# A change to a kernel

A Trainium2 kernel in raw Bass. Each change is traced through the code before it is run; then its result is given, and at the end why.

## The inputs

From the reference program:

~~~python
D_MODEL = 1024
BATCH = 1
SEQ = 1024
DEPTH = 1
MIX_WIDTH = D_MODEL
PLE_DIM = 256
DA_WIDTH = MIX_WIDTH // 2
DA_HEADS = 4
DA_V_DIM = DA_WIDTH // DA_HEADS
DA_HEAD_DIM = DA_V_DIM // 2
ROT_DIM = DA_HEAD_DIM // 4
ROPE_THETA = 500000.0
Q_BLOCK = 128
HG_WIDTH = MIX_WIDTH - DA_WIDTH
HG_HEADS = 4
HG_KEY_DIM = HG_WIDTH // HG_HEADS
HG_VAL_DIM = HG_WIDTH // HG_HEADS
CHUNK = 64
D_FF = 2816
CONV_WIDTH = 3
EPS = 1e-6
IN_SPLIT_SIZES = (
    DA_HEADS * 2 * DA_HEAD_DIM,
    DA_HEADS * 2 * DA_HEAD_DIM,
    DA_HEADS * DA_V_DIM,
    HG_HEADS * HG_KEY_DIM,
    HG_HEADS * HG_KEY_DIM,
    HG_HEADS * HG_KEY_DIM,
    HG_HEADS * HG_VAL_DIM,
    HG_HEADS * HG_VAL_DIM,
)
IN_COLS = sum(IN_SPLIT_SIZES)
IN_SPLIT_POINTS = tuple(int(c) for c in np.cumsum(IN_SPLIT_SIZES)[:-1])
HEAD_DIM = 64
CONV_HEADS = 4
ATTN_HEADS = 8
SGU_HEADS = 4
CONV_W = CONV_HEADS * HEAD_DIM
ATTN_W = ATTN_HEADS * HEAD_DIM
SGU_W = SGU_HEADS * HEAD_DIM
D_MIX = CONV_W + ATTN_W + SGU_W
def setup_inputs(seed=0):
    out = dict(first_inputs(seed))
    for name, value in second_inputs(seed + 1).items():
        if name != "x":
            out[name + "_2"] = value
    return out
def setup_inputs(seed=0):
    import zlib
    import numpy as np
    out = dict(_drawn_inputs(seed))
    spreads = {}
    factors = {'lam_q1': 64.0,
     'hg_lb_gamma': 3.104,
     'ffn_conv_b': 5.149,
     'norm_ple_g': 6.537,
     'q_norm_g_2': 5.144,
     'k_norm_g_2': 7.132,
     'sgu_norm_g_2': 6.376,
     'sgu_b_2': 4.696,
     'norm3_g_2': 36.358}
    for name, (base, spread) in spreads.items():
        noise = np.random.default_rng([zlib.crc32(name.encode()), seed]).standard_normal(out[name].shape)
        drawn = base * np.exp(spread * noise) if base else spread * noise
        out[name] = jnp.asarray(drawn.astype(out[name].dtype))
    for name, factor in factors.items():
        out[name] = (out[name] * factor).astype(out[name].dtype)
    return out
~~~

## The kernel

This version passes the check below. Parts that the changes do not touch are left out, as marked.

~~~python
import itertools
from contextlib import ExitStack
import numpy as np
import concourse.bass as bass
from concourse import mybir
F32 = mybir.dt.float32
F32R = mybir.dt.float32r
I32 = mybir.dt.int32
ALU = mybir.AluOpType
ACT = mybir.ActivationFunctionType
AX_X = mybir.AxisListType.X
P = 128
T = 1024
HALF = 512
KT = 8
# ... lines 16 to 22 left out
HEADS = 4
LEVELS = 7
EPS = 1e-6
# ... lines 26 to 48 left out
U_OUTH = U_OUT + KT
U_PLE = U_OUTH + KT
U_SB = U_PLE + KT
U_CV = U_SB + 3 * HEADS
U_SV = U_CV + 3
U_CV1 = U_SV + 2
U_SU = U_CV1 + 3
U_OUT2 = U_SU + 2
U_PLE2 = U_OUT2 + KT
# ... lines 58 to 62 left out
N_PLE = N_FFN + 1
N_FIN = N_PLE + 1
N_1 = N_FIN + 1
N_QK = N_1 + 1
N_SG = N_QK + HEADS
# ... lines 68 to 75 stand in the diff
H_MIX, H_PLE, H_1, H_3 = range(0, 4 * KT, KT)
E_A22, E_S1, E_S3, E_A11, E_S2, E_A12, E_S4 = range(7)
B_OF = ("T4", "T1", "T3", "B11", "T2", "B21", "B22")
BANK = (0, 1, 2, 3, 4, 3, 4)
BANK_FIRST = (0, 4, 1, 6, 5, 6, 5)
# ... lines 81 to 104 left out
        self.slot = [(order if n < switch else late_order)[n % 4] for n in range(self.entries)]
        self.before = [max([m for m in range(n) if self.slot[m] == self.slot[n]], default=None)
                       for n in range(self.entries)]
# ... lines 108 to 130 left out
    before = 0 if ff is FF1 else FF1.n_pairs + 2 * FF1.groups
# ... lines 132 to 142 left out
def half_no(u, hf):
    return 2 * u + hf + 1
SEGS = [seg for j in range(KT) for seg in
        ([(j, HALF * (j // 4), P * (j % 4 + 1), True)] + ([(j, 0, HALF, False)] if j >= 4 else []))]
NSEG = len(SEGS)
def filling(u0, n, slots, nk=KT, first=0, end=None):
    steps = [(u, hf, k) for u in range(u0, u0 + n) for hf in range(2) for k in range(nk)][first:end]
    return [steps[i * len(steps) // slots:(i + 1) * len(steps) // slots] for i in range(slots)]
def finished(slot, nk=KT):
# ... lines 152 to 154 left out
def da_slots(h):
    if h + 1 < HEADS:
        return filling(*da_fill(h), 3 * KT + 3)
    steps = filling(*da_fill(h), 1)[0]
    return [[steps.pop(0) for _ in range(n)] for n in (1, 1, 0) + (1, 2, 1) * (KT - 1) + (1, 1, 0)]
def da_calm(u):
    h, n = divmod(u - U_DA - 6, 3)
# ... lines 162 to 166 left out
def hg_slots(h):
    steps = filling(*hg_fill(h), 1)[0]
    counts = (5, 6, 3, 3, 2, 3, 2, 4, 2, 1, 2, 1, 2, 3, 2, 2, 2, 3)
    slots = [[steps.pop(0) for _ in range(n)] for n in counts]
    return slots
def out_fill():
    return [[]] * 5 + filling(U_OUT, KT, 2 * LEVELS - 1, HEADS, 0, 51)
def out_bank(j, hf):
    return 6 + hf if j % 2 and j < 6 else hf
# ... lines 176 to 188 stand in the diff
        def at(name, cols, off, dt=F32, parts=P):
            shape = [parts, *cols] if isinstance(cols, tuple) else [parts, cols]
            return nc.alloc_sbuf_tensor_at(name, shape, dt, offset=SBUF_BASE + off)
        def sem(name):
            return ctx.enter_context(nc.semaphore(name))
        KB = 1024
        a_hi = at("a_hi", (KT, T), 0, F32R)
        a_lo = at("a_lo", (KT, T), 32 * KB, F32R)
# ... lines 197 to 200 left out
        w_raw = at("w_raw", (2, T), 160 * KB)
# ... lines 202 to 223 left out
        heads = (cst[:, 24:56], cst[:, 8:40])
# ... lines 225 to 273 left out
        sk = [at("sk_even", (2, T), S0), at("sk_odd", (2, T), 128 * KB)]
        sv = at("sv", T, S0 + 8 * KB)
        svt = at("svt", (KT, P), S0 + 12 * KB)
        sb = at("sb", (4, HALF), S0 + 16 * KB)
        sa = at("sa", (4, HALF), S0 + 24 * KB)
        srem = at("srem", (2, T + 8), S0 + 32 * KB)
# ... lines 280 to 285 stand in the diff
        cp = at("cp", T + 8, S0 + 12 * KB)
        gv = at("gv", (2, T), S0 + 20 * KB)
        gu = at("gu", (2, T), TMP)
        gvt = at("gvt", (2, KT, P), S0 + 48 * KB)
        gw = at("gw", (4, P), S0 + 32 * KB)
        gb = at("gb", (2, P), S0 + 34 * KB)
        gmask = at("gmask", P, S0 + 35 * KB)
        p_raw = [at(f"p_raw{k}", T, S0 + o * KB) for k, o in enumerate((32, 56))]
        e_hi = at("e_hi", (PT, T), S0 + 40 * KB, F32R)
        e_lo_ = [at(f"e_lo_{k}", T, S0 + o * KB, F32R) for k, o in enumerate((32, 56))]
# ... lines 296 to 300 left out
        class Operands:
            def __init__(self, name, places, hidden, squares):
                self.comb = [[at(f"{name}_comb{n}{j}", (4, HALF), pl[n] * KB, F32R) for n in range(2)]
                             for j, pl in enumerate(places)]
# ... lines 305 to 323 left out
        late_sq = [of1.square, of2.square]
        quarter = [w_raw[:, i // 2, i % 2 * HALF:(i % 2 + 1) * HALF] for i in range(4)]
# ... lines 326 to 329 left out
        uv_row = uv[:, :, :].rearrange("p a b -> p (a b)")
        conv = at("conv", T, TMP + 8256 + 4096)
        def ring(tile, r):
            return tile[:, r // 2, r % 2 * HALF:(r % 2 + 1) * HALF]
        ps = ctx.enter_context(nc.psum_tensor("ps", [P, 8, HALF], F32))
# ... lines 335 to 340 stand in the diff
        param_in = sem("param_in")
        w_in = [sem(f"w_in{s}") for s in range(2)]
        w_hi_done = sem("w_hi_done")
        w_split = sem("w_split")
        acc_full = sem("acc_full")
        acc_free = sem("acc_free")
        x_in = [sem(f"x_in{k}") for k in range(KT)]
        x_out = sem("x_out")
# ... lines 349 to 354 left out
        st_sum = sem("st_sum")
        st_var = sem("st_var")
        st_root = sem("st_root")
        st_inv = sem("st_inv")
# ... lines 359 to 364 stand in the diff
        act_step = sem("act_step")
        x_done = sem("x_done")
        xf_ready = sem("xf_ready")
        pos_in = sem("pos_in")
# ... lines 369 to 410 left out
        sq_qk = sem("sq_qk")
        z_mm = sem("z_mm")
        sb_done = sem("sb_done")
        sa_done = sem("sa_done")
# ... lines 415 to 417 left out
        swt_ready = sem("swt_ready")
        so_mm = sem("so_mm")
        so_out = sem("so_out")
# ... lines 421 to 456 left out
        sv_tr = sem("sv_tr")
        sv_ready = sem("sv_ready")
        qk2_ready = sem("qk2_ready")
# ... lines 460 to 468 left out
        def _(sp_):
            sp_.dma_start(vec[:, :], io["vec"]).then_inc(vec_in, 16)
            for k in range(KT):
                sp_.dma_start(x[:, k, :], io["x"][:, k, :]).then_inc(x_in[k], 16)
                if k < 2:
                    sp_.dma_start(w_raw[:, k, :], io["w_mix"][k]).then_inc(w_in[k], 16)
                elif k == 2:
                    sp_.dma_start(posi[:, :], io["pos"]).then_inc(pos_in, 16)
                    sp_.dma_start(cst[:, :], io["cst"]).then_inc(param_in, 16)
                    sp_.dma_start(ident[:, :], io["ident"]).then_inc(param_in, 16)
            sp_.dma_start(swapm[:, :], io["swap"]).then_inc(swap_in, 16)
            def load_mix(u):
                sp_.wait_ge(w_split, u - 1)
                sp_.dma_start(w_raw[:, u % 2, :], io["w_mix"][u]).then_inc(w_in[u % 2], 16)
# ... lines 483 to 511 left out
            def spread_factors(n):
                i = SPREAD.index(n)
                sp_.wait_ge(st_inv, n + 1)
# ... lines 515 to 532 left out
            def weights(name, u0, n, cols=(T, T), first=0, skip=0):
                src = io[name]
                def load(i, s, u):
                    sp_.wait_ge(w_split, u - 1)
                    sp_.dma_start(w_raw[:, s, 0:cols[s]],
                                  src[bass.ds(2 * i + s + skip, 1), :, 0:cols[s]].rearrange("u p n -> (u p) n")
                                  ).then_inc(w_in[s], 16)
                with sp_.Fori(first, n // 2, 1) as i:
                    for s in range(2):
                        load(i, s, u0 + 2 * i + s)
            def load_quarter(ff, name, q, i):
                n = ff.pair0 + q
                if q == 0 and i % 2 and ff.turn == 0:
                    sp_.wait_ge(w_split, U_OUT)
                elif q == 0:
                    sp_.wait_ge(w_split, (U_PLE, U_PLE2)[ff.turn] - 1 + i // 2)
# ... lines 549 to 567 left out
            for k in range(2 * KT):
                u = U_OUT + k
                sp_.wait_ge(w_split, u - 1)
                sp_.dma_start(w_raw[:, u % 2, 0:HALF], io["w_out"][k]).then_inc(w_in[u % 2], 16)
                if k == 0:
                    spread_factors(N_HG + HEADS - 2)
                if k == 1:
                    sp_.wait_ge(acc_full, half_no(U_OUT - 1, 1))
                    for j in range(KT):
                        sp_.dma_start(xpart[j][:, :], io["x"][:, KORD[j], :]).then_inc(x_in[j], 16)
                    load_quarter(FF1, "w_gu", 0, 3)
                    load_quarter(FF1, "w_gu", 0, 1)
            def load_chunk(ff, name, g, c):
# ... lines 581 to 590 left out
                src = io[name][g, :, c * HALF:(c + 1) * HALF]
                if c % 2:
                    sp_.dma_start(quarter[0], src).then_inc(quarter_in[0], 16)
                else:
                    sp_.dma_start(chunk[:, :], src).then_inc(chunk_in, 16)
# ... lines 596 to 605 left out
            def load_p(ff, name, k):
                sp_.wait_ge(f_full, ff.done(ff.n_pairs - 1, E_S1))
                sp_.dma_start(p_raw[k][:, :], io[name][:, k, :]).then_inc(p_in[k], 16)
            def feed_forward_weights(ff, first, second, p_name, emb_name, u0):
# ... lines 610 to 630 left out
                    load_chunk(ff, second, ff.groups - 1, c)
                for h in range(2):
                    load_emb(ff, emb_name, 1, h)
                for u in range(u0, u0 + 2):
                    sp_.wait_ge(e_lo, (ff.emb_entry(1, 1) if u > u0 else ff.down_entry(ff.groups - 1, 3)) + 1)
# ... lines 636 to 642 stand in the diff
            sp_.wait_ge(out_done, 16 * KT)
        @block.gpsimd
        def _(pool):
            pool.memset(der[:, DER["zero"]:DER["zero"] + 1], 0.0).then_inc(der_ready, 1)
            pool.wait_ge(der_ready, 1)
# ... lines 648 to 652 left out
            def split(u0, n, cols=(T, T)):
                def one_unit(u, s, turn, high_there, calm=None):
                    if not high_there:
                        if calm:
                            pool.wait_ge(w_ready, calm[0])
                        pool.wait_ge(w_in[s], 16 * (turn + 1))
                        pool.wait_ge(acc_full, half_no(u - 2, 1))
                        nc.gpsimd.tensor_tensor(w_hi[:, s, 0:cols[s]], w_raw[:, s, 0:cols[s]],
                                                zero.to_broadcast([P, cols[s]]), ALU.add).then_inc(w_hi_done, 1)
# ... lines 662 to 664 left out
                    nc.gpsimd.tensor_tensor(w_lo[:, s, 0:cols[s]], w_raw[:, s, 0:cols[s]],
                                            w_hi[:, s, 0:cols[s]].bitcast(F32), ALU.subtract).then_inc(w_split, 1)
# ... lines 667 to 685 left out
            def lows_and_sums(ff, u0, cols, q):
                for u in range(u0, u0 + KT):
                    s = u % 2
                    pool.wait_ge(w_hi_done, u + 1)
                    nc.gpsimd.tensor_tensor(w_lo[:, s, 0:cols], w_raw[:, s, 0:cols],
                                            w_hi[:, s, 0:cols].bitcast(F32), ALU.subtract).then_inc(w_split, 1)
# ... lines 692 to 700 left out
            def feed_forward(ff, q1, u0):
                tt = nc.gpsimd.tensor_tensor
                def unit_low(u):
                    pool.wait_ge(w_hi_done, u + 1)
                    tt(w_lo[:, u % 2, :], w_raw[:, u % 2, :], w_hi[:, u % 2, :].bitcast(F32),
                       ALU.subtract).then_inc(w_split, 1)
# ... lines 707 to 753 left out
            pool.wait_ge(w_split, U_OUT)
# ... lines 755 to 762 left out
        def _(pe):
            mm = nc.tensor.matmul
            def k_step(u, hf, k, s, hi, lo, nk, bank=None, free=None):
                bank = hf if bank is None else bank
                if k == 0 and hf == 0:
                    pe.wait_ge(w_split, u + 1)
                if k == 0 and free is not None:
                    pe.wait_ge(acc_free, free)
                elif k == 0 and bank == hf and not (isinstance(u, int) and half_no(u, hf) <= 2):
                    pe.wait_ge(acc_free, half_no(u, hf) - 2)
# ... lines 773 to 780 left out
            def gemm_half(u, hf, s, hi, lo, nk, wait_k=None, first=0, end=None):
                for k in range(first, nk if end is None else end):
                    if wait_k:
                        wait_k(k)
                    k_step(u, hf, k, s, hi, lo, nk)
            def fill(slot):
                for u, hf, k in slot:
                    k_step(u, hf, k, u % 2, a_hi, a_lo, KT)
            def fill_out(slot):
                for u, hf, k in slot:
# ... lines 791 to 796 left out
                    k_step(u, hf, k, u % 2, a_hi, a_lo, HEADS, out_bank(j, hf), free)
            def gated_half(u, hf, k):
                if k == 0 and hf == 0:
                    pe.wait_ge(w_split, u + 1)
                if k == 0:
                    pe.wait_ge(acc_free, half_no(u, hf) - (4 if u > U_OUTH else 2))
                bank = 2 * ((u - U_OUTH) % 2) + hf
                cols = slice(hf * HALF, hf * HALF + HALF)
                wh, wl = w_hi[:, u % 2, k * P:(k + 1) * P], w_lo[:, u % 2, k * P:(k + 1) * P]
                mm(ps[:, bank, :], wh, mg_hi[k][:, cols], start=(k == 0), stop=False)
                mm(ps[:, bank, :], wh, mg_lo[k][:, cols], start=False, stop=False)
                last = mm(ps[:, bank, :], wl, mg_hi[k][:, cols], start=False, stop=(k == HEADS - 1))
                if k == HEADS - 1:
                    last.then_inc(acc_full, 1)
            def gemm(u, s, hi, lo, nk, wait_k=None):
                gemm_half(u, 0, s, hi, lo, nk, wait_k)
                gemm_half(u, 1, s, hi, lo, nk)
            def gemm_loop(u0, n, hi, lo, nk, wait_k=None, first=0):
# ... lines 815 to 824 stand in the diff
                pe.wait_ge(st_inv, n + 1)
                for g, bank in enumerate((4, 2)):
                    for r in (0, 2, 1, 3):
                        rows_ = slice(64 * (r // 2), 64 * (r // 2) + 64)
                        for hh in range(2):
                            at_ = 32 * r + 16 * g + 8 * hh
                            last = mm(ps[64 * hh:64 * hh + 64, bank + r // 2, 256 * (r % 2):256 * (r % 2) + 256],
                                      ident[rows_, at_:at_ + 1].to_broadcast([64, 64]), hsm[rows_, :],
                                      start=True, stop=True)
                last.then_inc(st_bc, 1)
            def row_sums(src, first=0, more=False):
                for half, ones in enumerate((lower_rows, upper_rows)):
                    for r in range(4):
                        c = 2 * r + half
                        last = mm(ps[32 * r:32 * r + 32, 7, first:first + P], ones, src[:, c * P:(c + 1) * P],
                                  start=half == 0, stop=half == 1 and not more, skip_group_check=True)
                if more:
                    for r in range(4):
                        last = mm(ps[32 * r:32 * r + 32, 7, first:first + P], guard[:, 32 * r:32 * r + 32],
# ... lines 844 to 849 left out
            def row_bcast(n, bank, src=rsm):
                pe.wait_ge(st_inv, n + 1)
# ... lines 852 to 856 left out
                last.then_inc(st_bc, 1)
            def transposes(src, bank, done):
                for c in range(KT):
                    last = nc.tensor.transpose(ps[:, bank + c // 4, (c % 4) * P:(c % 4 + 1) * P],
                                               src[:, c * P:(c + 1) * P], ident[:, :])
                last.then_inc(done, 1)
# ... lines 863 to 872 left out
            def product(ff, of, q, i):
# ... lines 874 to 883 left out
                bank = (BANK if q else BANK_FIRST)[i]
# ... lines 885 to 887 left out
            def downward(ff, of, g):
                for c in range(4):
                    r = ff.place(ff.down_entry(g, c))
                    pe.wait_ge(e_lo, ff.down_entry(g, c) + 1)
                    for t in range(2):
                        for hf in range(2):
                            n = 2 * KT * (ff.group0 + g) + 4 * c + 2 * t + hf
                            bank = 5 + n % 3
# ... lines 896 to 936 left out
            def feed_forward(ff, of, u_last, n_stat, ss_count):
                t0 = 3 * KPAIR * ff.turn
                for first, end in ((0, 2), (2, 3), (3, 4)):
                    for i in range(4):
                        if first == 0:
                            pe.wait_ge(e_lo, ff.entry(0, i) + 1)
                            if i in (0, 2):
                                pe.wait_ge(acc_free, half_no(u_last - 1, i // 2))
# ... lines 945 to 1036 left out
            for h in range(HEADS):
                slots = da_slots(h)
# ... lines 1039 to 1067 left out
            for h in range(HEADS):
                u = U_HG + 5 * h
                slots = hg_slots(h) if h + 1 < HEADS else out_fill()
# ... lines 1071 to 1123 left out
                if h + 1 == HEADS:
                    pe.wait_ge(acc_free, half_no(U_OUT + 5, 1))
# ... lines 1126 to 1155 left out
            def embedding(n, q0, h0, u0, turn):
                gemm_half(u0, 0, 0, a_hi, a_lo, KT, lambda k: pe.wait_ge(h_lo, h0 + k + 1))
# ... lines 1158 to 1170 left out
                steps = [(0, 0), (0, 1), (1, 0), (1, 1)] + [(hf, k) for k in range(2, KT) for hf in range(2)]
# ... lines 1172 to 1199 left out
            pe.wait_ge(acc_free, half_no(U_SB, 1))
            row_bcast(N_FIN, 2, hsm[:, 0:P])
            def logits(p, n):
                j, k0, w, _ = SEGS[n]
                s = NSEG * p + n
                for hh in range(2):
                    if s >= 2:
                        pe.wait_ge(sa_done, 2 * (s - 2) + hh + 1)
                    r = slice(64 * hh, 64 * hh + 64)
                    mm(ps[:, 2 + 2 * (s % 2) + hh, 0:w], sk[p % 2][r, 0, j * P:(j + 1) * P],
                       sk[p % 2][r, 1, k0:k0 + w], start=True, stop=True).then_inc(z_mm, 1)
            def turn(p, n, hh):
                w = SEGS[n][2]
                s = NSEG * p + n
                pe.wait_ge(sw_ready, 2 * s + hh + 1)
                pe.wait_ge(swt_ready, 2 * s + hh)
# ... lines 1216 to 1219 left out
            def values(p, n):
                j, k0, w, masked = SEGS[n]
                s = NSEG * p + n
                if n == 0 and p or n == 4:
                    pe.wait_ge(so_out, 2 * p + n // 4)
                pe.wait_ge(swt_ready, 2 * s + 2)
                for b in range(w // P):
                    for hh in range(2):
                        r = slice(64 * hh, 64 * hh + 64)
                        last = mm(ps[r, 7, (j % 4) * P:(j % 4 + 1) * P], svt[:, k0 // P + b, r],
# ... lines 1230 to 1258 stand in the diff
                    if n == 1:
# ... lines 1260 to 1269 stand in the diff
            def gate_transposes(j, bank):
                pe.wait_ge(gn_ready, j + 1)
                transposes(gv[:, j, :], bank, g_tr)
            def gate_mix(j):
                pe.wait_ge(gt_ready, 2)
                if j:
                    pe.wait_ge(g_done, 2)
                for hh in range(2):
                    for c in range(KT):
                        last = mm(ps[:, 4 + 2 * hh + c // 4, (c % 4) * P:(c % 4 + 1) * P], gvt[:, j, c, :],
                                  gw[:, 2 * j + hh, :], start=True, stop=True)
                last.then_inc(gs_mm, 1)
            for j in range(2):
                gemm(U_SV + j, (U_SV + j) % 2, a_hi, a_lo, KT)
            proj(U_CV1, 0)
            pe.wait_ge(so_out, 2 * HEADS)
            pe.wait_ge(g_sq, 2)
            head_sums()
# ... lines 1288 to 1322 left out
        def _(dve):
            tt = nc.vector.tensor_tensor
            ts = nc.vector.tensor_scalar
            stt = nc.vector.scalar_tensor_tensor
            steps = [0]
            def step(ins):
                ins.then_inc(dve_step, 1)
                steps[0] += 1
                dve.wait_ge(dve_step, steps[0])
            def col(name, j=0, n=1):
                return vec[:, bass.ds(VEC[name] + j, n)]
            def dcol(name, j=0, n=1):
                return der[:, bass.ds(DER[name] + j, n)]
            def leave(u, dst, first=0, bank=0):
                for hf in range(2):
                    dve.wait_ge(acc_full, half_no(u, hf))
                    tt(dst[:, first + hf * HALF:first + (hf + 1) * HALF], ps[:, bank + hf, :],
                       rstd[:, hf * HALF:(hf + 1) * HALF], ALU.mult).then_inc(acc_free, 1)
            def leave_half(u, hf, dst, bank=None):
                dve.wait_ge(acc_full, half_no(u, hf))
                tt(dst[:, hf * HALF:(hf + 1) * HALF], ps[:, hf if bank is None else bank, :], rstd[:, hf * HALF:(hf + 1) * HALF],
                   ALU.mult).then_inc(acc_free, 1)
            def evict(slot, u0, dsts):
                for u, hf in finished(slot):
                    leave_half(u, hf, dsts[u - u0])
            def prep(q, k, gain, xk, h):
                dve.wait_ge(h_hi, h + k + 1)
                stt(a_lo[:, k, :], xk, gain, a_hi[:, k, :].bitcast(F32), ALU.mult,
                    ALU.subtract).then_inc(h_lo, 1)
                dve.wait_ge(sq_ready, q + k + 1)
# ... lines 1353 to 1363 stand in the diff
                dve.wait_ge(st_root, n + 1)
                nc.vector.reciprocal(rsm[:, :], rsm[:, :]).then_inc(st_inv, 1)
            def da_guard(h):
                if h:
                    dve.wait_ge(st_sum, N_DA + h)
                sums = dsum[:, h % 2, 0, :].rearrange("p (c o) -> p c o", o=1).to_broadcast([P, KT, 16])
                stt(guard[:, :].rearrange("p (c r) -> p c r", c=KT), sums, P * EPS, sums, ALU.mult,
                    ALU.mult).then_inc(guarded, 1)
            def da_inverse(h):
                dve.wait_ge(st_sum, N_DA + h + 1)
                ts(rsm[:, :], ps[:, 7, 0:P], 1.0 / P, None, ALU.mult).then_inc(st_var, 1)
            def da_root(h):
                dve.wait_ge(st_root, N_DA + h + 1)
                nc.vector.reciprocal(rsm[:, :], rsm[:, :]).then_inc(st_inv, 1)
            def table(n, off):
                a, w, dst = ang[:, 0:64], ang2[:, 0:64], turn_[n][:, :]
                step(ts(w, a, float(np.float32(1.0 / TWO_PI)), off, ALU.mult, ALU.add))
                step(ts(w, w, MAGIC, None, ALU.add))
                step(ts(w, w, MAGIC, None, ALU.subtract))
# ... lines 1383 to 1386 left out
                ts(dst, dst, -3.1415925, None, ALU.max).then_inc(ang_ready, 1)
# ... lines 1388 to 1392 left out
            def products():
# ... lines 1394 to 1397 left out
                tt(dcol("lamp", 1), col("lam", 2), col("lam", 3), ALU.mult).then_inc(lam_ready, 1)
                step(tt(dcol("lb", 0, 8), col("gamma0", 0, 8), col("gamma1", 0, 8), ALU.max))
                step(tt(dcol("g0", 0, 8), col("gamma0", 0, 8), dcol("lb", 0, 8), ALU.subtract))
                tt(dcol("g1", 0, 8), col("gamma1", 0, 8), dcol("lb", 0, 8), ALU.subtract).then_inc(g_ready, 1)
# ... lines 1402 to 1435 left out
            def row_max(h, qt, m):
# ... lines 1437 to 1441 left out
                ts(rows[:, m, 1:2], rows[:, m, 0:1], -0.125, None, ALU.mult).then_inc(max_ready, 1)
# ... lines 1443 to 1486 left out
            for h in range(HEADS):
                u_next = da_fill(h)[0]
                slots = da_slots(h)
                if h + 1 < HEADS:
                    next_ = [dq[(h + 1) % 2][:, 0, :], dv[:, :], dq[h % 2][:, 1, :] if h + 2 < HEADS else hq[0][:, :]]
                else:
                    next_ = [hz[0][0][:, :], hz[0][1][:, :]]
# ... lines 1494 to 1550 left out
            for h in range(HEADS):
# ... lines 1552 to 1554 left out
                next_ = [hq[o][:, :], hz[o][0][:, :], hz[o][1][:, :]]
                u_next = hg_fill(h)[0]
                slots = hg_slots(h) if h + 1 < HEADS else out_fill()
# ... lines 1558 to 1562 left out
                def decay_pairs(l):
                    src, first = decays(l)
# ... lines 1565 to 1602 left out
                def decay(l, g):
                    hs, n = 1 << l, HALF >> (l + 1)
                    src, first = decays(l)
                    nb = T >> l
                    at_ = first + g * (nb // 2)
# ... lines 1608 to 1792 left out
            for n in range(KT):
# ... lines 1794 to 1796 left out
                dve.wait_ge(acc_free, half_no(U_OUTH + n, 1))
# ... lines 1798 to 1886 left out
            ts(fin, ps[:, 7, 0:P], 1.0 / T, EPS, ALU.mult, ALU.add).then_inc(st_var, 1)
            dve.wait_ge(st_root, N_FIN + 1)
            nc.vector.reciprocal(fin, fin).then_inc(st_inv, 1)
            dve.wait_ge(st_inv, N_FIN + 1)
            step(stt(both, ps[:, 7, P:2 * P], 1.0 / T, fin, ALU.mult, ALU.mult))
            step(tt(both, both, fin, ALU.mult))
            ts(both, both, EPS, None, ALU.add).then_inc(st_var, 1)
            dve.wait_ge(st_root, N_1 + 1)
            step(nc.vector.reciprocal(both, both))
            tt(both, both, fin, ALU.mult).then_inc(st_inv, 1)
# ... lines 1897 to 1899 left out
            def remains(p, n, hh):
                _, _, w, masked = SEGS[n]
# ... lines 1902 to 1911 left out
            def weights(p, n, hh):
                _, _, w, masked = SEGS[n]
                s = NSEG * p + n
                a = sa[:, 2 * (s % 2) + hh, 0:w]
                dve.wait_ge(sa_done, 2 * s + hh + 1)
                if masked:
                    step(tt(a[:, w - P:w], a[:, w - P:w], ctri[:, :], ALU.mult))
                dve.wait_ge(scanned, 2 * s + hh + 1)
                if s >= 2:
                    dve.wait_ge(sw_tr, 2 * (s - 2) + hh + 1)
                top = T if masked else T - SEGS[n - 1][2]
                tt(sw[:, 2 * (s % 2) + hh, 0:w], a, srem[:, hh, top - w + 1:top + 1],
# ... lines 1924 to 1953 stand in the diff
                step(ts(cc[:, 0, :], cp[:, 0:T], col("conv2_w0", j), None, ALU.mult))
                step(stt(cc[:, 0, :], cp[:, 1:T + 1], col("conv2_w1", j), cc[:, 0, :], ALU.mult, ALU.add))
                step(stt(cc[:, 0, :], cp[:, 2:T + 2], col("conv2_w2", j), cc[:, 0, :], ALU.mult, ALU.add))
                tt(mix[:, j, :], cc[:, 0, :], cc[:, 2, :], ALU.mult).then_inc(mix_ready, 1)
                dve.wait_ge(mix_ready, 2 * HEADS + j + 1)
            def gate_bias(j):
                dve.wait_ge(gs_mm, j + 1)
                for hh in range(2):
                    r = slice(64 * hh, 64 * hh + 64)
                    tt(chunks(mix[r, 6 + j, :], P), banks(4 + 2 * hh)[r, :].rearrange("p (n t) -> p n t", t=P),
                       gb[r, j, :].rearrange("p (o t) -> p o t", o=1).to_broadcast([64, KT, P]),
# ... lines 1965 to 1969 left out
            dve.wait_ge(so_out, 2 * HEADS)
# ... lines 1971 to 1978 left out
            tt(gw[:, :, :], gw[:, :, :], gmask[:, :].rearrange("p (o t) -> p o t", o=1)
               .to_broadcast([P, 4, P]), ALU.mult).then_inc(gw_ready, 1)
            dve.wait_ge(st_bc, bc_no(N_SG))
# ... lines 1982 to 2001 left out
            def squared_tiles(q):
# ... lines 2003 to 2010 left out
                stt(pad[:, 0:T], pad[:, 0:T], 0.0, rstd[:, :], ALU.max, ALU.mult).then_inc(hid_ready, 1)
                some(2 * KT)
                dve.wait_ge(f_full, FF2.done(q, E_A12))
                stt(uv[:, 0, :], ps[:, bk[E_A12], :], 0.0, rstd[:, 0:HALF], ALU.max, ALU.mult).then_inc(f_read, 1)
# ... lines 2015 to 2017 left out
                stt(uv[:, 1, :], uv[:, 1, :], 0.0, rstd[:, HALF:T], ALU.max, ALU.mult).then_inc(hid_ready, 1)
# ... lines 2019 to 2026 left out
        def _(act):
            def av(out, in_, f, **kw):
                return nc.scalar.activation(out, in_, f, **kw)
            steps = [0]
            def step(ins):
                ins.then_inc(act_step, 1)
                steps[0] += 1
                act.wait_ge(act_step, steps[0])
# ... lines 2035 to 2037 left out
            def col(name, j=0, n=1):
                return vec[:, VEC[name] + j:VEC[name] + j + n]
            def dcol(name, j=0, n=1):
                return der[:, DER[name] + j:DER[name] + j + n]
            def prep(q, k, gain, xk):
                av(a_hi[:, k, :], xk, ACT.Copy, scale=gain).then_inc(h_hi, 1)
# ... lines 2044 to 2046 left out
            def head_sqrt(n):
                act.wait_ge(st_var, n + 1)
                av(hsm[:, :], hsm[:, :], ACT.Sqrt).then_inc(st_root, 1)
            def row_sqrt(n, src=rsm[:, :]):
                act.wait_ge(st_var, n + 1)
                av(src, src, ACT.Sqrt).then_inc(st_root, 1)
            def keep_rstd(n, bank=5):
                act.wait_ge(st_bc, bc_no(n))
                av(rstd[:, :], banks(bank), ACT.Copy).then_inc(rstd_ready, 1)
            def gammas():
# ... lines 2057 to 2060 left out
                av(dcol("lame", 0, 2), ps[:, 7, 0:2], ACT.Exp).then_inc(lam_exp, 1)
# ... lines 2062 to 2067 left out
            def first_high(k):
                act.wait_ge(x_in[k], 16)
                av(a_hi[:, k, :], x[:, k, :], ACT.Copy, scale=col("norm_mix", k)).then_inc(h_hi, 1)
# ... lines 2071 to 2251 left out
            def entry_high(ff, e):
                if e >= ff.entry0 + ff.entries:
                    return
                kind, q, i = ff.kinds[e - ff.entry0]
# ... lines 2256 to 2265 left out
                if kind == "emb":
                    act.wait_ge(quarter_in[2 + i], 16 * ff.emb_loads(q))
                    src = quarter[2 + i]
                elif kind == "down" and i % 2:
                    act.wait_ge(quarter_in[0], 16 * first_loads(ff, None, q, i))
                    src = quarter[0]
                elif kind == "down":
                    act.wait_ge(chunk_in, 16 * (2 * (ff.group0 + q) + i // 2 + 1))
                    src = chunk[:, :]
                elif i == E_A11:
                    act.wait_ge(quarter_in[0], 16 * first_loads(ff, q))
                    src = quarter[0]
                elif i == E_A12:
                    act.wait_ge(quarter_in[1], 16 * (n + 1))
                    src = quarter[1]
                elif i == E_A22:
                    act.wait_ge(quarter_in[3], 16 * (n + 2 * ff.turn + 1))
                    src = quarter[3]
                elif i == E_S3:
                    act.wait_ge(s_ready, 4 * n + 2)
                    src = quarter[2]
                else:
                    act.wait_ge(s_ready, 4 * n + {E_S1: 1, E_S2: 3, E_S4: 4}[i])
                    src = asum[:, :]
# ... lines 2290 to 2306 left out
            def squared_high(q, k):
                n = FF1.n_pairs + NB * q + k
                src = uv_row if k else pad[:, 0:T]
# ... lines 2310 to 2335 left out
            def last_down(ff, q, gain, u0):
# ... lines 2337 to 2342 left out
                act.wait_ge(w_in[0], 16 * (u0 // 2 + 1))
                act.wait_ge(f_full, ff.down_done(ff.groups - 1, 2 * KT - 1))
                av(w_hi[:, 0, :], w_raw[:, 0, :], ACT.Copy).then_inc(w_hi_done, 1)
                for n in range(KT + 4, 2 * KT):
                    leave_embedding(ff.turn, n)
                act.wait_ge(w_in[1], 16 * (u0 // 2 + 1))
                act.wait_ge(e_mm, ff.emb_done(1, 1))
                av(w_hi[:, 1, :], w_raw[:, 1, :], ACT.Copy).then_inc(w_hi_done, 1)
# ... lines 2351 to 2354 left out
            for n in range(KT):
# ... lines 2356 to 2362 left out
                act.wait_ge(acc_free, half_no(U_OUTH + n, 1))
# ... lines 2364 to 2386 left out
            def final_high(k):
                if k < KT - 1:
                    act.wait_ge(a_free, k + 1)
                av(a_hi[:, k, :], x[:, k, :], ACT.Copy, scale=dcol("fin_n1", k)).then_inc(h_hi, 1)
            def embedding(u0, turn, n):
                row_sqrt(n)
                keep_rstd(n)
                for k in range(KT):
                    for hf in range(2):
                        c = slice(hf * HALF, (hf + 1) * HALF)
                        act.wait_ge(acc_free, half_no(u0 + k, hf))
# ... lines 2398 to 2404 left out
                    if turn:
                        act.dma_start(io["out"][:, k, :], x[:, k, :]).then_inc(out_done, 16)
                    else:
# ... lines 2408 to 2412 left out
                        av(to[:, 1, :], x[:, k, :], ACT.Square, scale=col("final", k)).then_inc(sq_ready, 1)
                        act.dma_start(x_back[:, k, :], x[:, k, :]).then_inc(x_out, 16)
# ... lines 2415 to 2421 left out
            act.dma_start(past[:, :], io["past"]).then_inc(tri_in, 16)
            act.dma_start(ctri[:, :], io["ctri"]).then_inc(tri_in, 16)
            def betas(p, n, hh, rest):
# ... lines 2425 to 2432 left out
                else:
# ... lines 2434 to 2436 left out
                    av(sa[:, 2 * (s % 2) + hh, 0:w], z, ACT.Sigmoid).then_inc(sa_done, 1)
            def turned_weights(p, n, hh):
                w = SEGS[n][2]
                s = NSEG * p + n
# ... lines 2441 to 2443 left out
                av(swt[:, 2 * (s % 2) + hh, 0:w], ps[:, 6, 0:w], ACT.Copy).then_inc(swt_ready, 1)
            def out_rows(p, n):
                j, _, _, masked = SEGS[n]
                if j % 4 == 3 and (j < 4 or not masked):
                    act.wait_ge(so_mm, 2 * (NSEG * p + n) + 2)
                    c = slice(j // 4 * HALF, (j // 4 + 1) * HALF)
                    av(mix[:, 2 + p, c], ps[:, 7, :], ACT.Copy).then_inc(so_out, 1)
            def square(p, t):
                act.wait_ge(acc_free, half_no(U_SB + 3 * p + t, 1))
                act.wait_ge(st_sum, N_QK + p)
                av((c_buf, ss)[t][:, :], sk[p % 2][:, t, :], ACT.Square).then_inc(sq_qk, 1)
            for p in range(HEADS):
                if p == 0:
                    square(0, 0)
# ... lines 2458 to 2465 stand in the diff
                        betas(p, n, 1, True)
                    if n == 0:
                        act.wait_ge(sv_tr, p + 1)
                        av(svt[:, :, :], banks(6).rearrange("p (c e) -> p c e", c=KT),
                           ACT.Copy).then_inc(sv_ready, 1)
                    if 1 <= n <= NSEG:
                        turned_weights(p, n - 1, 0)
                    if n < NSEG:
                        betas(p, n, 0, False)
                        betas(p, n, 1, False)
                    if 1 <= n <= NSEG:
# ... lines 2477 to 2486 stand in the diff
            act.dma_start(gmask[:, :], io["gmask"]).then_inc(gate_in, 16)
            for j in range(2):
                act.wait_ge(acc_free, half_no(U_SV + j, 1))
                av(gv[:, j, :], gv[:, j, :], ACT.Gelu).then_inc(gelu_done, 1)
# ... lines 2491 to 2493 left out
            head_sqrt(N_SG)
            for j in range(2):
                act.wait_ge(g_tr, j + 1)
                av(gvt[:, j, :, :], banks(6 - 4 * j).rearrange("p (c e) -> p c e", c=KT),
                   ACT.Copy).then_inc(gt_ready, 1)
            for j in range(2):
                act.wait_ge(acc_free, half_no(U_SU + j, 1))
                av(gu[:, j, :], gu[:, j, :], ACT.Gelu).then_inc(gelu_done, 1)
                output_weights_high(U_OUT2 + j, T)
# ... lines 2503 to 2505 left out
                else:
                    act.wait_ge(xf_ready, 1)
                    av(rstd[:, :], rstd_f[:, :], ACT.Copy).then_inc(xf_ready, 1)
# ... lines 2509 to 2522 left out
            act.wait_ge(acc_full, half_no(U_OUT2 + KT - 1, 1))
            entry_high(FF2, FF2.entry0 + 2)
            entry_high(FF2, FF2.entry0 + 3)
            act.wait_ge(acc_free, half_no(U_OUT2 + KT - 1, 1))
# ... lines 2527 to 2571 left out
def kernel(**inputs):
# ... lines 2573 to 2588 left out
    vecs = {
# ... lines 2590 to 2593 left out
        "qn": cols(np.tile(v["q_norm_g_2"][0], 2), 1), "kn": cols(np.tile(v["k_norm_g_2"][0], 2), 1),
# ... lines 2595 to 2624 left out
    arrays["w_mix2"] = tiles(v["w_in_2"][0], order)
# ... lines 2626 to 2633 left out
    io = {k: nc.dram_tensor(f"in_{k}", a.shape, mybir.dt.from_np(a.dtype), kind="ExternalInput").ap()
          for k, a in arrays.items()}
    io["out"] = nc.dram_tensor("out_x", (P, KT, T), F32, kind="ExternalOutput").ap()
# ... lines 2637 to 2640 left out
~~~

## The check

Each version is built for the chip and then run in the instruction-level simulator with its race detector on. The run must end, and the outputs must be finite and agree with the reference within bounds. A version can fail by a data race, a semaphore race, a deadlock, NaN or inf, wrong values, a read of memory that it has not written, or a refusal by the build. The simulator fills memory that was never written with NaN and refuses most reads of bytes that still belong to an earlier tile. The race detector takes semaphore waits and drains, with what follows from them, as order. Queue order serves between TensorE's matmuls and transposes, except in the row-tile case below; on another engine it does not order a compute instruction's write after an earlier compute instruction's read, whatever the distance. It also counts as data races, when nothing orders them, two engines on one PSUM bank and 32-partition quadrant, reads included; two matmuls from different row tiles of one tiling mode into one bank and quadrant; and two Pool instructions in which different Q7 cores both read or both write the same 16 partitions, the cores being counted from each operand's start partition. A wait on an engine's compute instruction covers its earlier compute instructions. Most reads of SBUF or PSUM bytes last written under another tensor's name are refused, padding included.

## Change 1, to the kernel above

~~~diff
--- before.py
+++ after.py
@@ -68,8 +68,9 @@
 N_2 = N_SG + 1
 N_3 = N_2 + 1
 SPREAD = tuple(range(N_DA, N_HG + HEADS - 1))
+SPREAD_QK = tuple(range(N_QK + 1, N_QK + HEADS))
 def bc_no(n):
-    return n + 1 - len([m for m in SPREAD if m <= n])
+    return n + 1 - len([m for m in SPREAD + SPREAD_QK if m <= n])
 F_MIX = 0
 F_MIX2 = F_MIX + KT
 Q_MIX, Q_FFN, Q_PLE, Q_1, Q_2, Q_3 = range(0, 6 * KT, KT)
@@ -176,13 +177,15 @@
 def out_tail():
     return [filling(U_OUT, KT, 1, HEADS, a, b)[0] for a, b in ((51, 55), (55, 60), (60, 64))]
 def sb_fill(p):
-    return (U_SB + 3 * (p + 1), 2) if p + 1 < HEADS else (U_CV, 3)
+    return (U_SB + 3 * (p + 1), 3)
 def sb_slots(p):
     n = 2 * NSEG + 2
     if p + 1 == HEADS:
         return filling(*sb_fill(p), n)
     steps = filling(*sb_fill(p), 1)[0]
-    return [[steps.pop(0) for _ in range(2 if i < 2 or 15 <= i < 19 else 1)] for i in range(n)]
+    counts = [3] * 8 + [2] * 4 + [1] * 4 + [2] * 2 + [1] * 8
+    return [[steps.pop(0) for _ in range(m)] for m in counts]
+S_SUM = 14
 def bass_two_blocks(nc, io):
     ctx = ExitStack()
     with ctx:
@@ -280,6 +283,7 @@
         sw = at("sw", (4, HALF), S0 + 41 * KB)
         swt = at("swt", (4, HALF), S0 + 49 * KB)
         hsm = at("hsm", T // 4, S0 + 57 * KB)
+        spread_qk = at("spread_qk", (2, T), -15 * KB)
         past = at("past", T, TMP)
         ctri = at("ctri", P, TMP + 4 * KB)
         cc = at("cc", (3, T), S0)
@@ -335,6 +339,7 @@
         def banks(a, n=2):
             return ps[:, a:a + n, :].rearrange("p a b -> p (a b)")
         x_back = nc.dram_tensor("x_back", (P, KT, T), F32, kind="Internal").ap()
+        qk_factors = nc.dram_tensor("qk_factors", (HEADS - 1, 4, 4, T // 4), F32, kind="Internal").ap()
         factors = nc.dram_tensor("factors", (len(SPREAD), KT, P), F32, kind="Internal").ap()
         rope = nc.dram_tensor("rope", (3, 8, T), F32, kind="Internal").ap()
         vec_in = sem("vec_in")
@@ -359,6 +364,8 @@
         st_bc = sem("st_bc")
         fac_out = sem("fac_out")
         fac_in = sem("fac_in")
+        qk_fac_out = sem("qk_fac_out")
+        qk_fac_in = sem("qk_fac_in")
         guarded = sem("guarded")
         rstd_ready = sem("rstd_ready")
         dve_step = sem("dve_step")
@@ -636,7 +643,22 @@
                     sp_.dma_start(w_raw[:, u % 2, :], io[emb_name][NE + u - u0]).then_inc(w_in[u % 2], 16)
             feed_forward_weights(FF1, "w_gu", "w_dn", "p", "w_ple", U_PLE)
             weights("w_ple", U_PLE, KT, first=1, skip=NE)
-            weights("w_mix2", U_SB, U_OUT2 - U_SB)
+            def spread_qk_factors(p):
+                sp_.wait_ge(st_inv, N_QK + p + 1)
+                sp_.dma_start(qk_factors[p - 1].rearrange("r g c -> (r g) c"), hsm[0:P:8, :]).then_inc(qk_fac_out, 16)
+                sp_.wait_ge(qk_fac_out, 16 * p)
+                sp_.wait_ge(qk2_ready, 2 * p)
+                for t in range(2):
+                    for hh in range(2):
+                        src = qk_factors[p - 1, :, 2 * t + hh, :].rearrange("(o r) c -> o r c", o=1)
+                        sp_.dma_start(spread_qk[64 * hh:64 * hh + 64, t, :].rearrange("p (r c) -> p r c", r=4),
+                                      src.to_broadcast([64, 4, T // 4])).then_inc(qk_fac_in, 16)
+            for u in range(U_SB, U_OUT2):
+                p, t = divmod(u - U_SB, 3)
+                if t == 2 and 2 <= p <= HEADS:
+                    spread_qk_factors(p - 1)
+                sp_.wait_ge(w_split, u - 1)
+                sp_.dma_start(w_raw[:, u % 2, :], io["w_mix2"][u - U_SB]).then_inc(w_in[u % 2], 16)
             weights("w_out2", U_OUT2, KT)
             feed_forward_weights(FF2, "w_f1", "w_f2", "p2", "w_ple2", U_PLE2)
             weights("w_ple2", U_PLE2, KT, first=1, skip=NE)
@@ -815,10 +837,10 @@
                 with pe.Fori(first, n // 2, 1) as i:
                     for s in range(2):
                         gemm(u0 + 2 * i + s, s, hi, lo, nk, wait_k if s == 0 else None)
-            def head_sums():
+            def head_sums(bank=7):
                 for g, src in enumerate((c_buf, ss)):
                     for r in range(4):
-                        last = mm(ps[32 * r:32 * r + 32, 7, 0:256], heads[g], src[:, 256 * r:256 * r + 256],
+                        last = mm(ps[32 * r:32 * r + 32, bank, 0:256], heads[g], src[:, 256 * r:256 * r + 256],
                                   start=g == 0, stop=g == 1, skip_group_check=True)
                 last.then_inc(st_sum, 1)
             def head_bcast(n):
@@ -1230,29 +1252,25 @@
                                   swt[:, 2 * (s % 2) + hh, b * P:(b + 1) * P], start=(masked and b == 0),
                                   stop=((j < 4 or not masked) and b == w // P - 1), skip_group_check=True)
                 last.then_inc(so_mm, 2)
+            def norm_fill(p, slot):
+                for step in slot:
+                    if step == (U_SB + 3 * (p + 1) + 2, 1, 0):
+                        pe.wait_ge(st_var, N_QK + p + 2)
+                    fill([step])
+            gemm_half(U_SB + 2, 1, U_SB % 2, a_hi, a_lo, KT, end=3)
+            pe.wait_ge(sq_qk, 2)
+            head_sums()
+            gemm_half(U_SB + 2, 1, U_SB % 2, a_hi, a_lo, KT, first=3, end=6)
+            pe.wait_ge(xf_ready, 1)
+            head_bcast(N_QK)
+            gemm_half(U_SB + 2, 1, U_SB % 2, a_hi, a_lo, KT, first=6)
+            pe.wait_ge(qk2_ready, 2)
+            logits(0, 0)
+            logits(0, 1)
             for p in range(HEADS):
                 u = U_SB + 3 * p
-                at_ = 3 if p else 6
-                if p:
-                    gemm_half(u + 2, 0, (u + 2) % 2, a_hi, a_lo, KT)
-                    pe.wait_ge(so_out, 2 * p)
-                    pe.wait_ge(sa_done, 2 * NSEG * p)
-                    pe.wait_ge(swt_ready, 2 * NSEG * p)
-                else:
-                    gemm_half(u + 2, 1, (u + 2) % 2, a_hi, a_lo, KT, end=3)
-                pe.wait_ge(sq_qk, 2 * p + 2)
-                head_sums()
-                gemm_half(u + 2, 1, (u + 2) % 2, a_hi, a_lo, KT, first=at_ - 3, end=at_)
-                if p == 0:
-                    pe.wait_ge(xf_ready, 1)
-                head_bcast(N_QK + p)
-                gemm_half(u + 2, 1, (u + 2) % 2, a_hi, a_lo, KT, first=at_)
-                pe.wait_ge(qk2_ready, 2 * p + 2)
+                more = p + 1 < HEADS
                 slots = sb_slots(p)
-                logits(p, 0)
-                logits(p, 1)
-                pe.wait_ge(acc_free, half_no(u + 2, 1))
-                transposes(sv, 6, sv_tr)
                 for n in range(NSEG + 2):
                     if 2 <= n + 1 < NSEG:
                         logits(p, n + 1)
@@ -1260,10 +1278,30 @@
                         pe.wait_ge(sv_ready, p + 1)
                     if n >= 2:
                         values(p, n - 2)
+                    if n == 0:
+                        if p:
+                            norm_fill(p, slots[0])
+                        pe.wait_ge(acc_free, half_no(u + 2, 1))
+                        pe.wait_ge(swt_ready, 2 * NSEG * p)
+                        transposes(sv, 6, sv_tr)
+                        if p == 0:
+                            norm_fill(p, slots[0])
+                        norm_fill(p, slots[1])
+                        continue
                     for hh in range(2):
-                        if 1 <= n <= NSEG:
+                        if n <= NSEG:
                             turn(p, n - 1, hh)
-                        if n <= NSEG:
+                        if n == NSEG and hh and more:
+                            pe.wait_ge(qk2_ready, 2 * p + 4)
+                            logits(p + 1, 0)
+                            logits(p + 1, 1)
+                        if n <= NSEG and more:
+                            norm_fill(p, slots[2 * n + hh])
+                            if 2 * n + hh == S_SUM:
+                                pe.wait_ge(sq_qk, 2 * p + 4)
+                                pe.wait_ge(acc_free, half_no(u + 4, 1))
+                                head_sums(1)
+                        elif n <= NSEG:
                             fill(slots[2 * n + hh])
             def proj(u, hf):
                 gemm_half(u, hf, u % 2, a_hi, a_lo, KT)
@@ -1353,11 +1391,15 @@
                 if q + k:
                     dve.wait_ge(ss_ready, q + k)
                 tt(ss[:, :], ss[:, :], sq[:, k % 2, 0:T], ALU.add).then_inc(ss_ready, 1)
-            def head_inverse(n):
+            def head_mean(n, bank=7):
                 dve.wait_ge(st_sum, n + 1)
-                ts(hsm[:, :], ps[:, 7, 0:256], 1.0 / 64, EPS, ALU.mult, ALU.add).then_inc(st_var, 1)
+                ts(hsm[:, :], ps[:, bank, 0:256], 1.0 / 64, EPS, ALU.mult, ALU.add).then_inc(st_var, 1)
+            def head_factor(n):
                 dve.wait_ge(st_root, n + 1)
                 nc.vector.reciprocal(hsm[:, :], hsm[:, :]).then_inc(st_inv, 1)
+            def head_inverse(n):
+                head_mean(n)
+                head_factor(n)
             def row_inverse(n, scale):
                 dve.wait_ge(st_sum, n + 1)
                 ts(rsm[:, :], ps[:, 7, 0:P], scale, EPS, ALU.mult, ALU.add).then_inc(st_var, 1)
@@ -1924,30 +1966,37 @@
                    ALU.mult).then_inc(sw_ready, 1)
             step(nc.vector.memset(srem[:, :, T:T + 1], 1.0))
             dve.wait_ge(tri_in, 32)
+            leave_half(U_SB + 2, 0, sv[:, :], 4)
+            head_inverse(N_QK)
+            dve.wait_ge(st_bc, bc_no(N_QK))
+            for t, gain in enumerate((dcol("qn"), col("kn"))):
+                stt(sk[0][:, t, :], sk[0][:, t, :], gain, banks(4 - 2 * t), ALU.mult, ALU.mult).then_inc(qk2_ready, 1)
+            leave_half(U_SB + 2, 1, sv[:, :])
+            dve.wait_ge(x_out, 16 * KT)
             for p in range(HEADS):
-                u = U_SB + 3 * p
-                n = N_QK + p
-                leave_half(u + 2, 0, sv[:, :], None if p else 4)
-                head_inverse(n)
-                dve.wait_ge(st_bc, bc_no(n))
-                for t, gain in enumerate((dcol("qn"), col("kn"))):
-                    stt(sk[p % 2][:, t, :], sk[p % 2][:, t, :], gain, banks(4 - 2 * t), ALU.mult,
-                        ALU.mult).then_inc(qk2_ready, 1)
-                leave_half(u + 2, 1, sv[:, :])
                 slots = sb_slots(p)
                 u_next = sb_fill(p)[0]
                 if p + 1 < HEADS:
-                    next_ = [sk[(p + 1) % 2][:, 0, :], sk[(p + 1) % 2][:, 1, :]]
+                    next_ = [sk[(p + 1) % 2][:, 0, :], sk[(p + 1) % 2][:, 1, :], sv[:, :]]
                 else:
                     next_ = [cc[:, j, :] for j in range(3)]
-                dve.wait_ge(x_out, 16 * KT)
                 for n in range(NSEG + 1):
                     if n < NSEG:
                         remains(p, n, 0)
                         remains(p, n, 1)
                         weights(p, n, 0)
                         weights(p, n, 1)
+                    if p + 1 < HEADS:
+                        if 2 * n == S_SUM:
+                            head_mean(N_QK + p + 1, 1)
+                        elif 2 * n == S_SUM + 4:
+                            head_factor(N_QK + p + 1)
                     evict(slots[2 * n] + slots[2 * n + 1], u_next, next_)
+                    if p + 1 < HEADS and 2 * n == S_SUM + 8:
+                        dve.wait_ge(qk_fac_in, 64 * (p + 1))
+                        for t, gain in enumerate((dcol("qn"), col("kn"))):
+                            stt(sk[(p + 1) % 2][:, t, :], sk[(p + 1) % 2][:, t, :], gain, spread_qk[:, t, :],
+                                ALU.mult, ALU.mult).then_inc(qk2_ready, 1)
             def short_conv(j):
                 dve.wait_ge(acc_free, half_no((U_CV1 if j else U_CV) + 2, 1))
                 step(tt(cp[:, 2:T + 2], cc[:, 0, :], cc[:, 1, :], ALU.mult))
@@ -2458,8 +2507,8 @@
                     square(0, 1)
                     act.wait_ge(st_bc, bc_no(N_1))
                     av(rstd_f[:, :], banks(2), ACT.Copy).then_inc(xf_ready, 1)
-                head_sqrt(N_QK + p)
-                act.wait_ge(x_out, 16 * KT)
+                    head_sqrt(N_QK)
+                    act.wait_ge(x_out, 16 * KT)
                 for n in range(NSEG + 2):
                     if n < NSEG:
                         betas(p, n, 0, True)
@@ -2477,10 +2526,11 @@
                         turned_weights(p, n - 1, 1)
                     if n >= 2:
                         out_rows(p, n - 2)
-                    if n == 10 and p + 1 < HEADS:
-                        square(p + 1, 0)
-                if p + 1 < HEADS:
-                    square(p + 1, 1)
+                    if p + 1 < HEADS:
+                        if n in (4, 6):
+                            square(p + 1, n // 2 - 2)
+                        elif n == 8:
+                            head_sqrt(N_QK + p + 1)
             act.wait_ge(so_out, 2 * HEADS)
             act.dma_start(gw[:, :, :], io["gw"]).then_inc(gate_in, 16)
             act.dma_start(gb[:, :, :], io["gb"]).then_inc(gate_in, 16)
~~~

### Trace

1. Hunks in order.
- `SPREAD_QK` is N_QK+1..N_QK+3; `bc_no` skips them.
- `sb_fill` now gives 3 units per pair; `sb_slots` gets new counts; `S_SUM = 14`.
- New SBUF tensor `spread_qk` (2,T) at -15 KB; new DRAM `qk_factors`; semaphores `qk_fac_out`, `qk_fac_in`.
- SP: `spread_qk_factors`, with the `w_mix2` loop unrolled.
- PE: `head_sums(bank)`, `norm_fill`, a prologue for pair 0, and the pair loop reordered. Banks 0 to 7 are touched, and several waits are removed.
- DVE: `head_inverse` split in two; pair loop reordered, with `sv` evicted inside it.
- ACT: squares at n = 4 and 6, `head_sqrt` at n = 8.

2. Slot arithmetic. `SEGS` has 8 + 4 = 12 entries, so NSEG = 12 and there are 26 slots. The counts list has 8+4+4+2+8 = 26 entries and sums to 24+8+4+4+8 = 48 = 3·2·8 steps. Running totals: 9 at slot 2 (q half 0 done), 18 at slot 5 (q half 1), 24 at slot 7, 32 at slot 11 (k half 1), 40 at slot 17 (v half 0), 41 at slot 18 (v half 1 begins), 48 at slot 25. PE uses slots 0 and 1 at n = 0 and slots 2..25 at n = 1..12; DVE evicts 2n and 2n+1 for n = 0..12. The two agree.

3. Does `head_sums(1)` collide in bank 1? It comes after slot 14, behind `acc_free, half_no(u + 4, 1)`, so k half 1 has left bank 1. Only v half 0, in bank 0, is open then. Step (v,1,0) in slot 18 first meets `pe.wait_ge(st_var, N_QK + p + 2)`, which `head_mean` raises once it has read bank 1. Closed.

4. Can the engines wait in a circle? PE at n = 7 wants `sq_qk` 2p+4. ACT's second square is at n = 6 and wants k half 1 evicted, which DVE does at n = 5 (slot 11). DVE's `head_mean` at n = 7 wants that PE sum; ACT's `head_sqrt` at n = 8 wants `head_mean`; `head_factor` at n = 9 wants the root. Each points to an earlier trip or an earlier place in the same trip. Then SP waits for `st_inv`, and DVE at n = 11 waits for `qk_fac_in` 64(p+1). SP reaches `spread_qk_factors(1)` before loading U_SB+8, having loaded U_SB+7 behind `w_split` ≥ U_SB+6, that is, unit U_SB+5 split, which needs U_SB+3 computed in pair 0. Pair 0 fills only U_SB+3..5, so nothing there waits for U_SB+8. PE wants `qk2_ready` 2p+4 at n = 12, after DVE's n = 11. No cycle in the printed lines.

5. Is the DMA layout right? `hsm[0:P:8]` gives 16 rows at partitions 32r+16g+8hh, the same partitions as `at_` in `head_bcast`. They are stored as (r, 2g+hh) and read back at `2 * t + hh` with column 256r. Matches. Overwriting `hsm`: the next pair's `head_mean` follows DVE's `qk_fac_in` wait, and SP issued those loads only after `qk_fac_out` 16p. Overwriting `spread_qk`: SP waits for `qk2_ready` 2p, which includes the previous reads by DVE. What else lives at -15 KB stands in lines left out, so that space cannot be checked.

6. `sk` and `sv`. DVE's `stt` on `sk` follows ACT's square through `sq_qk`, `head_sums` and `st_sum`. `sv` is overwritten at DVE n = 8 on an `acc_full` from a matmul issued after the transposes of `sv`, and a wait on a PE instruction covers earlier ones. Both ordered. The `stt` operands all lie in SBUF from partition 0, which is legal.

7. Removed waits on PE. The old head of each later pair had
`pe.wait_ge(so_out, 2 * p)`, `pe.wait_ge(sa_done, 2 * NSEG * p)` and `pe.wait_ge(swt_ready, 2 * NSEG * p)`.
The `swt_ready` wait survives before the transposes. For `sa_done`, `logits` has its own: s = 12(p+1) and the next each wait for segment s-2 per head, together covering banks 2 to 5. For `so_out`, the surviving wait is in `values`: `if n == 0 and p or n == 4`, reached at trip n = 2. What else writes bank 7 before that?

8. `transposes(sv, 6, sv_tr)` writes `ps[:, bank + c // 4, ...]` for c = 0..7: bank 6 for c < 4 and bank 7 for c = 4..7, on all partitions. ACT's copy into `svt` reads `banks(6)`, confirming two banks. `values` accumulates in `ps[r, 7, ...]`, and `out_rows` reads `ps[:, 7, :]` into `mix`. So the transposes of pair 1 at n = 0 overwrite the bank that holds pair 0's second group of outputs.

9. Run the boundary p = 0 to 1. PE at n = 13 issues `values(0, 11)`; segment 11 is (7, 0, 512, False), which ends the group. ACT at its n = 13 runs `out_rows(0, 11)`: it waits for `so_mm` 24, reads bank 7, and raises `so_out` to 2. PE next enters p = 1, n = 0: slot 0 (three steps of U_SB+6 into bank 0), `acc_free, half_no(U_SB+5, 1)`, `swt_ready` 24, then the transposes.

10. Does one of those waits imply `so_out` 2? `swt_ready` 24 is raised by `turned_weights(0, 11, 1)` in ACT's n = 12, before `out_rows(0, 11)` on ACT; a wait on a compute instruction covers its engine's earlier compute instructions, not later ones. `acc_free` for U_SB+5 half 1 comes from DVE's n = 12 eviction, whose `acc_full` is from slot 25, before `values(0, 11)`. `w_split` for U_SB+6 depends on its load and on the k unit U_SB+4. The early logits wait only for `sa_done` of segments 10 and 11. None follows ACT's read. `so_out` 2 is next demanded at `values(1, 0)`, two trips after the write.

11. Is it harmless through queue order? PE's transposes and its own values run in order, but ACT is another engine. ACT's read of bank 7 and PE's write are unordered on the same bank and all quadrants. The Trainium skill's PSUM page says two engines on one bank and quadrant at once collide, without arbitration. It recurs at pairs 2 and 3. If PE wins, `mix` also takes transposed v instead of attention rows.

12. Rest, briefly. For p = 0 the prologue keeps `sq_qk`, `xf_ready` and `qk2_ready`, and bank 7's earlier sum has been read before `st_inv` lets `head_bcast` through. The last pair uses plain `fill` from n = 1, and slots 0 and 1 never contain (U_CV+2, 1, 0), so no stray `st_var` wait appears.

13. Weighing. The certain fault is the dropped `so_out` wait: from pair 1 on, the transposes write bank 7 with no order against ACT's `out_rows` read. The unseen place at -15 KB is only a possibility. The forecast is a data race in PSUM bank 7 at the first pair boundary.

Verdict before the run: it fails with a data race (chance of passing: 4 in 100).

### Result

The version failed with a data race.

~~~text
PsumBankConflict: PSUM bank conflict (core 0): Activation READ(ps) and the earlier PE WRITE(ps) both use PSUM bank 7, partitions 0-31, and nothing orders them: the earlier instruction is PE instruction #7810 and engine Activation is only synchronized with PE instructions through #7793.
Prior Instruction I-11947 :  PE Matmult out=[dt.float32@ps_set+3968:[[4096, 128], [1, 128]]] in=[dt.float32@ident_63_set:[[128, 128], [1, 128]], dt.float32@sv_134_set+896:[[1024, 128], [1, 128]]] start_tensor_calc=True stop_tensor_calc=True is_transpose=True tile_size=(128, 128) tile_position=(0, 0)  update:S[sv_tr]++1
Current Instruction I-24836 : ACT Activation wait:S[so_mm]>=24 out=[dt.float32@mix_54_set+2560:[[8192, 128], [1, 512]]] in=[dt.float32@ps_set+3584:[[4096, 128], [1, 512]], 0, 1, 0] func=ActivationFunctionType.Copy  update:S[so_out]++1
~~~

## Trying a fix

Steps 7 to 11 found this fault. Prior PE I-11947 is the last transpose of `sv` (`sv_tr`) into bank 7; current Activation I-24836 is `out_rows(0, 11)`, waiting for `so_mm` 24. The repair must supply `so_out` 2p before `transposes(sv, 6, sv_tr)`, since the wait in `values` comes two trips late.

~~~diff
--- before.py
+++ after.py
@@ -1284,4 +1284,5 @@
                         pe.wait_ge(acc_free, half_no(u + 2, 1))
                         pe.wait_ge(swt_ready, 2 * NSEG * p)
+                        pe.wait_ge(so_out, 2 * p)
                         transposes(sv, 6, sv_tr)
                         if p == 0:
~~~

`so_out` reaches 2p only after ACT has read bank 7 for the previous pair, so each later transpose follows that read. No circle arises: the needed `values(p - 1, 11)` precedes the wait in PE's order, and ACT reaches `out_rows` before it asks for the new `sv_tr`. The remaining risk is a hidden second fault, chiefly whatever left-out lines place at -15 KB under `spread_qk`. A pass is likelier than not. Chance of passing: 80 in 100.

The patched version passed the check.

The run confirms that the one added wait clears the check; the patched version was not run on a chip. The patch cures the fault: ACT's copy out of bank 7 now completes before PE's transposes write there. It holds the transposes, and the PE work queued behind them, until that copy is done; for later pairs slot 0 still comes ahead of the wait. The `so_out` wait in `values` at n = 0 is now redundant but harmless. No second place to mend shows.

## Why change 1 failed

The deciding rule is the check's: two engines may not use one PSUM bank and quadrant unordered. The Trainium skill's PSUM page gives the hazard behind it, two engines on one bank and quadrant at the same time. Before the change `pe.wait_ge(so_out, 2 * p)` stood ahead of both `head_sums` and the transposes. A chip would be harmed if the accesses overlap: that page gives PSUM_COLLISION and wrong data. If PE wins without overlap, `mix` takes transposed v (not run).

The trace in hindsight. Steps 7 to 10 decided it: the deleted `so_out` wait, bank 7, and no other wait that follows the copy.

Step 6 is too wide in "The `stt` operands all lie in SBUF": that holds for the `stt` in the pair loop, which reads `spread_qk`, but the one for pair 0 ahead of the loop reads `banks(4 - 2 * t)` in PSUM. It is one PSUM input, as before the change, so nothing turns on it.

Step 10 is false in "The early logits wait only for `sa_done` of segments 10 and 11": `pe.wait_ge(qk2_ready, 2 * p + 4)` stands just before them. It comes from DVE's n = 11 and still does not follow ACT's copy, so the conclusion holds.

Step 5's doubt about -15 KB rested on left-out lines; the patched version passed with that tensor unchanged. The recurrence at pairs 2 and 3 was not shown by a run, since the failing run stopped at the first pair boundary.

To carry over. When a change deletes or moves a wait, list the accesses that it ordered and check that each pair that still conflicts is ordered by the waits that remain, directly or through a chain. For PSUM, between engines, that means every access by one engine after another engine's access to the same bank and quadrant, counting each bank that an operation such as a two-bank transpose touches.
